# A change to a kernel

A Trainium2 kernel in Tile. Each change is traced through the code before it is run; then its result is given, and at the end why.

## The reference

~~~python
import math
import jax
import jax.numpy as jnp
from jax import lax
import numpy as np
D_MODEL = 2048
BATCH = 1
SEQ = 256
DEPTH = 1
DIFF_WIDTH = D_MODEL // 2
SB_WIDTH = D_MODEL - DIFF_WIDTH
DIFF_QK_DIM = 64
DIFF_V_DIM = 2 * DIFF_QK_DIM
DIFF_HEADS = DIFF_WIDTH // DIFF_V_DIM
SB_HEAD_DIM = 128
SB_HEADS = SB_WIDTH // SB_HEAD_DIM
D_FF = 4 * D_MODEL
ROPE_THETA = 500000.0
ROPE_FRACTION_DEN = 4
BLOCK_Q = 128
NORM_EPS = 1e-6
NEG_INF = -1e30
PROJ_SPLITS = (
    2 * DIFF_HEADS * DIFF_QK_DIM,
    2 * DIFF_HEADS * DIFF_QK_DIM,
    DIFF_HEADS * DIFF_V_DIM,
    SB_HEADS * SB_HEAD_DIM,
    SB_HEADS * SB_HEAD_DIM,
    SB_HEADS * SB_HEAD_DIM,
)
PROJ_WIDTH = sum(PROJ_SPLITS)
kernel_name = "hymba_diff_stickbreaking_hybrid"
def rmsnorm(x, g):
    xf = x.astype(jnp.float32)
    y = xf * lax.rsqrt(jnp.mean(jnp.square(xf), axis=-1, keepdims=True) + NORM_EPS)
    return (y * g.astype(jnp.float32)).astype(x.dtype)
def partial_rotary(x, pos):
    d = x.shape[-1]
    rot = d // ROPE_FRACTION_DEN
    half = rot // 2
    inv_freq = ROPE_THETA ** (-jnp.arange(0, rot, 2, dtype=jnp.float32) / rot)
    ang = pos.astype(jnp.float32)[:, None] * inv_freq[None, :]
    cos = jnp.cos(ang)[None, :, None, :]
    sin = jnp.sin(ang)[None, :, None, :]
    xr = x[..., :rot].astype(jnp.float32)
    x1, x2 = xr[..., :half], xr[..., half:]
    rotated = jnp.concatenate([x1 * cos - x2 * sin, x2 * cos + x1 * sin], axis=-1)
    return jnp.concatenate([rotated.astype(x.dtype), x[..., rot:]], axis=-1)
def to_blocks(a):
    b, s = a.shape[0], a.shape[1]
    return jnp.swapaxes(a.reshape(b, s // BLOCK_Q, BLOCK_Q, *a.shape[2:]), 0, 1)
def from_blocks(a):
    a = jnp.swapaxes(a, 0, 1)
    return a.reshape(a.shape[0], a.shape[1] * a.shape[2], *a.shape[3:])
def differential_attention(q1, q2, k1, k2, v, lam):
    s_len = q1.shape[1]
    key_pos = jnp.arange(s_len)
    scale = DIFF_QK_DIM ** -0.5
    def block(args):
        qb1, qb2, qpos = args
        causal = key_pos[None, :] <= qpos[:, None]
        def probs(qb, k):
            sc = jnp.einsum("bqhd,bkhd->bhqk", qb, k,
                            preferred_element_type=jnp.float32) * scale
            return jax.nn.softmax(jnp.where(causal, sc, NEG_INF), axis=-1)
        w = probs(qb1, k1) - lam * probs(qb2, k2)
        return jnp.einsum("bhqk,bkhd->bqhd", w.astype(v.dtype), v)
    qpos = jnp.arange(s_len).reshape(-1, BLOCK_Q)
    out = lax.map(block, (to_blocks(q1), to_blocks(q2), qpos))
    return from_blocks(out)
def stick_breaking_attention(q, k, v):
    s_len = q.shape[1]
    key_pos = jnp.arange(s_len)
    scale = SB_HEAD_DIM ** -0.5
    def block(args):
        qb, qpos = args
        strict = key_pos[None, :] < qpos[:, None]
        z = jnp.einsum("bqhd,bkhd->bhqk", qb, k,
                       preferred_element_type=jnp.float32) * scale
        log_beta = jax.nn.log_sigmoid(z)
        log_one_minus = jnp.where(strict, jax.nn.log_sigmoid(-z), 0.0)
        log_stick = lax.cumsum(log_one_minus, axis=3, reverse=True) - log_one_minus
        a = jnp.where(strict, jnp.exp(log_beta + log_stick), 0.0)
        return jnp.einsum("bhqk,bkhd->bqhd", a.astype(v.dtype), v)
    qpos = jnp.arange(s_len).reshape(-1, BLOCK_Q)
    out = lax.map(block, (to_blocks(q), qpos))
    return from_blocks(out)
def setup_inputs(seed: int = 0) -> dict:
    key = jax.random.key(seed)
    ks = jax.random.split(key, 16)
    f32 = jnp.float32
    def normal(k, shape, scale):
        return jax.random.normal(k, shape, f32) * scale
    return {
        "x": normal(ks[0], (BATCH, SEQ, D_MODEL), 1.0),
        "ln1": 1.0 + normal(ks[1], (DEPTH, D_MODEL), 0.02),
        "w_in": normal(ks[2], (DEPTH, D_MODEL, PROJ_WIDTH), D_MODEL ** -0.5),
        "lambda_q1": normal(ks[3], (DEPTH, DIFF_QK_DIM), 0.1),
        "lambda_k1": normal(ks[4], (DEPTH, DIFF_QK_DIM), 0.1),
        "lambda_q2": normal(ks[5], (DEPTH, DIFF_QK_DIM), 0.1),
        "lambda_k2": normal(ks[6], (DEPTH, DIFF_QK_DIM), 0.1),
        "diff_head_norm": 1.0 + normal(ks[7], (DEPTH, DIFF_V_DIM), 0.02),
        "sb_head_norm": 1.0 + normal(ks[8], (DEPTH, SB_HEAD_DIM), 0.02),
        "w_out": normal(ks[9], (DEPTH, DIFF_WIDTH + SB_WIDTH, D_MODEL), (DIFF_WIDTH + SB_WIDTH) ** -0.5),
        "ln2": 1.0 + normal(ks[10], (DEPTH, D_MODEL), 0.02),
        "w_mlp_in": normal(ks[11], (DEPTH, D_MODEL, D_FF), D_MODEL ** -0.5),
        "w_mlp_out": normal(ks[12], (DEPTH, D_FF, D_MODEL), 0.2 * D_FF ** -0.5),
        "ln_f": 1.0 + normal(ks[13], (D_MODEL,), 0.02),
    }
def reference(x, ln1, w_in, lambda_q1, lambda_k1, lambda_q2, lambda_k2,
              diff_head_norm, sb_head_norm, w_out, ln2, w_mlp_in, w_mlp_out, ln_f):
    b, s_len, _ = x.shape
    pos = jnp.arange(s_len)
    split_points = list(np.cumsum(PROJ_SPLITS)[:-1])
    for l in range(DEPTH):
        lam_init = 0.8 - 0.6 * math.exp(-0.3 * l)
        h = rmsnorm(x, ln1[l])
        proj = h @ w_in[l]
        dq, dk, dv, sq, sk, sv = jnp.split(proj, split_points, axis=-1)
        dq = dq.reshape(b, s_len, DIFF_HEADS, 2, DIFF_QK_DIM)
        dk = dk.reshape(b, s_len, DIFF_HEADS, 2, DIFF_QK_DIM)
        q1 = partial_rotary(dq[..., 0, :], pos)
        q2 = partial_rotary(dq[..., 1, :], pos)
        k1 = partial_rotary(dk[..., 0, :], pos)
        k2 = partial_rotary(dk[..., 1, :], pos)
        dv = dv.reshape(b, s_len, DIFF_HEADS, DIFF_V_DIM)
        lam = (jnp.exp(jnp.sum(lambda_q1[l].astype(jnp.float32) * lambda_k1[l].astype(jnp.float32)))
               - jnp.exp(jnp.sum(lambda_q2[l].astype(jnp.float32) * lambda_k2[l].astype(jnp.float32)))
               + lam_init)
        diff_out = differential_attention(q1, q2, k1, k2, dv, lam)
        diff_out = rmsnorm(diff_out, diff_head_norm[l]) * (1.0 - lam_init)
        sq = sq.reshape(b, s_len, SB_HEADS, SB_HEAD_DIM)
        sk = sk.reshape(b, s_len, SB_HEADS, SB_HEAD_DIM)
        sv = sv.reshape(b, s_len, SB_HEADS, SB_HEAD_DIM)
        sb_out = rmsnorm(stick_breaking_attention(sq, sk, sv), sb_head_norm[l])
        mixed = jnp.concatenate([diff_out.reshape(b, s_len, DIFF_WIDTH),
                                 sb_out.reshape(b, s_len, SB_WIDTH)], axis=-1)
        x = x + mixed @ w_out[l]
        h = rmsnorm(x, ln2[l])
        x = x + jnp.square(jax.nn.relu(h @ w_mlp_in[l])) @ w_mlp_out[l]
    return rmsnorm(x, ln_f)
_first_inputs = setup_inputs
def setup_inputs(seed=0):
    import zlib
    import numpy as np
    out = dict(_first_inputs(seed))
    spreads = {}
    factors = {'ln1': 2.785,
     'lambda_q1': 4.798,
     'lambda_k1': 3.482,
     'lambda_q2': 8.0,
     'diff_head_norm': 6.236,
     'sb_head_norm': 5.155,
     'ln2': 8.0,
     'ln_f': 2.775}
    for name, (base, spread) in spreads.items():
        noise = np.random.default_rng([zlib.crc32(name.encode()), seed]).standard_normal(out[name].shape)
        drawn = base * np.exp(spread * noise) if base else spread * noise
        out[name] = jnp.asarray(drawn.astype(out[name].dtype))
    for name, factor in factors.items():
        out[name] = (out[name] * factor).astype(out[name].dtype)
    return out
_narrow_inputs = setup_inputs
def setup_inputs(seed=0):
    out = dict(_narrow_inputs(seed))
    wider = {'lambda_q2': 12.0, 'diff_head_norm': 3.85, 'sb_head_norm': 3.8, 'ln_f': 3.12}
    for name, times in wider.items():
        mean = out[name].mean()
        out[name] = (mean + times * (out[name] - mean)).astype(out[name].dtype)
    return out
_drawn_inputs = setup_inputs
def setup_inputs(seed=0):
    import zlib
    import numpy as np
    out = dict(_drawn_inputs(seed))
    spreads = {}
    factors = {'lambda_q2': 6.33}
    for name, (base, spread) in spreads.items():
        noise = np.random.default_rng([zlib.crc32(name.encode()), seed]).standard_normal(out[name].shape)
        drawn = base * np.exp(spread * noise) if base else spread * noise
        out[name] = jnp.asarray(drawn.astype(out[name].dtype))
    for name, factor in factors.items():
        out[name] = (out[name] * factor).astype(out[name].dtype)
    return out
~~~

## The kernel

This version passes the check below. Parts that the changes do not touch are left out, as marked.

~~~python
import math
from collections import deque
from contextlib import ExitStack
import concourse.bass as bass
import concourse.tile as tile
from concourse import mybir
from concourse.masks import make_identity
from concourse._compat import with_exitstack
F32 = mybir.dt.float32
F32R = mybir.dt.float32r
BF16 = mybir.dt.bfloat16
AF = mybir.ActivationFunctionType
ALU = mybir.AluOpType
AX = mybir.AxisListType
PSUM = bass.MemoryType.PSUM
P = 128
S = 256
D = 2048
DFF = 4 * D
NT = S // P
KT = D // P
NB = 512
CK = 4
HK = 2
HG = 4
EPS = 1e-6
NEG = -1e30
BIG = 3.0e38
LAM_INIT = 0.8 - 0.6 * math.exp(-0.3 * 0)
# ... lines 30 to 52 left out
):
    nc = tc.nc
    nc.scalar.preload_act_table_set("natural_log_exp_and_others")
    cpool = ctx.enter_context(tc.tile_pool(name="cpool", bufs=1))
    wpool = ctx.enter_context(tc.tile_pool(name="wpool", bufs=W_BUFS))
    spool = ctx.enter_context(tc.tile_pool(name="spool", bufs=S_BUFS))
    apool = ctx.enter_context(tc.tile_pool(name="apool", bufs=16))
# ... lines 60 to 79 stand in the diff
    nc.gpsimd.memset(negtri, -1.0)
    nc.gpsimd.affine_select(out=negtri, in_=negtri, compare_op=ALU.is_ge, fill=0.0,
                            base=0, pattern=[[-1, P]], channel_multiplier=1)
# ... lines 83 to 99 stand in the diff
        vc = tiny.tile([P, n], F32, tag=f"vc{n}", name=f"vc_{name}")
        nc.vector.tensor_scalar_min(vc, v, BIG)
        lv = tiny.tile([P, n], F32, tag=f"lv{n}", name=f"lv_{name}")
        nc.scalar.activation(lv, vc, AF.Ln)
        r0 = tiny.tile([P, n], F32, tag=f"r0{n}", name=f"r0_{name}")
        nc.scalar.activation(r0, lv, AF.Exp, scale=-0.5)
        a = tiny.tile([P, n], F32, tag=f"a{n}", name=f"a_{name}")
        nc.vector.scalar_tensor_tensor(a, vc, -0.5, r0, op0=ALU.mult, op1=ALU.mult)
        nc.vector.tensor_tensor(a, a, r0, op=ALU.mult)
        nc.vector.scalar_tensor_tensor(a, a, 1.5, r0, op0=ALU.add, op1=ALU.mult)
        nc.vector.scalar_tensor_tensor(r, v, BIG, a, op0=ALU.is_le, op1=ALU.mult)
# ... lines 111 to 125 left out
    chunks = []
    def add_chunk(view, products, after=None, pools=None):
        c = len(chunks)
        chunks.append(view)
        nh = CK // HK
        for h in range(nh):
            jobs.append((c, h, products, after if h == nh - 1 else None, pools))
    wt = {}
    sp = {}
    state = {"dma": 0, "conv": 0, "job": 0}
    def issue_dma():
# ... lines 137 to 149 stand in the diff
        i = state["conv"]
        if i >= len(jobs):
            return
        c, h, _, _, pools = jobs[i]
        state["conv"] += 1
        if c is None:
            return
# ... lines 157 to 165 stand in the diff
            issue_dma()
    side = deque()
    hooks = {}
    def tick(n=2):
        for task in list(side)[:n]:
            try:
                next(task)
            except StopIteration:
                side.remove(task)
# ... lines 175 to 187 left out
    def products_acc(get_acc, act, k0, first, last):
        def f(h, wh, wl):
            acc = get_acc()
            for j in range(HK):
                kt = k0 + h * HK + j
                a = act(kt)
                for t in range(NT):
                    st = slice(t * P, (t + 1) * P)
                    s0 = first and h == 0 and j == 0
# ... lines 197 to 203 stand in the diff
    def act_xs(kt):
        return xs[kt // HK][:, kt % HK]
    def act_mix(kt):
        return mixT[kt // HK][:, kt % HK]
    ps_acc = ctx.enter_context(tc.tile_pool(name="ps_acc", bufs=4, space=PSUM))
    ps_tp = ctx.enter_context(tc.tile_pool(name="ps_tp", bufs=1, space=PSUM))
    attn = ExitStack()
# ... lines 211 to 226 stand in the diff
    def x_columns(nb):
        def f():
            for p2 in (2 * nb, 2 * nb + 1):
                pool, tag = ((ps_tp, "tp"), (ps_o, "o"))[p2 % 2]
                tp = pool.tile([P, HK * S], F32, tag=tag, name=f"xtp{p2}")
                for j in range(HK):
                    kt = p2 * HK + j
                    for t in range(NT):
# ... lines 235 to 241 stand in the diff
    def x_norm():
        for nb in range(4):
            for t in range(NT):
                sumsq(ss1[:, t, nb:nb + 1], xt[nb][:, t, :], f"x{nb}{t}")
        ss1t = tiny.tile([P, NT], F32, tag="sst", name="ss1t")
# ... lines 247 to 285 stand in the diff
                    nc.tensor.transpose(tp[:, hh * S + t * P:hh * S + (t + 1) * P],
                                        src[:, t, h * P:(h + 1) * P], ident)
            yield
            nc.vector.tensor_copy(dst[:, hp * 2:hp * 2 + 2, :],
                                  tp.rearrange("p (h s) -> p h s", h=2))
        grp[kind] = dst
    def finish_pair(o, g, kt2, name):
        ov = o.rearrange("p (g c) -> p g c", c=P)
        sq = ap_.tile([P, 4, P], F32, tag="sq", name=f"sq_{name}", bufs=1)
        nc.scalar.activation(sq, ov, AF.Square)
        ss = tiny.tile([P, 4], F32, tag="hss", name=f"hss_{name}")
# ... lines 297 to 303 stand in the diff
        for i in range(4):
            nc.tensor.transpose(tp[:, i * P:(i + 1) * P], on[:, i, :], ident)
        yield
        mixT[kt2] = apool.tile([P, HK, 2, S], F32R, tag="act", name=f"mixT{kt2}")
        split_pair(mixT[kt2], tp, g, False)
    def diff_task(gi):
        while f"dk{gi}" not in grp:
            yield
        qT, kT, v = grp[f"dq{gi}"], grp[f"dk{gi}"], grp[f"dv{gi}", "src"]
        for h in range(HG):
            nm = f"d{gi}{h}"
            sc = ps_sc.tile([P, 2, 512], F32, tag="sc", name=f"sc_{nm}")
            for m in range(2):
                dm = slice(m * 64, (m + 1) * 64)
                nc.tensor.matmul(sc[:, m, P:3 * P], identb, dmask, start=True, stop=False,
                                 skip_group_check=True)
                nc.tensor.matmul(sc[:, m, 0:S], qT[dm, h, P:S], kT[dm, h, 0:S],
                                 start=False, stop=False, skip_group_check=True)
                nc.tensor.matmul(sc[:, m, S:S + P], qT[dm, h, 0:P], kT[dm, h, 0:P],
                                 start=False, stop=True, skip_group_check=True)
            yield
# ... lines 325 to 331 stand in the diff
                for m in range(2):
                    nc.scalar.activation(e[:, m, segs[qt]], sc[:, m, segs[qt]], AF.Exp,
                                         bias=nm4[:, qt, m:m + 1],
                                         accum_out=es[:, qt, m:m + 1])
# ... lines 336 to 346 stand in the diff
            for i in range(3):
                nc.tensor.transpose(tp[:, i * P:(i + 1) * P], w[:, i * P:(i + 1) * P], ident)
            wT = ap_.tile([P, 3 * P], F32, tag="wT", name=f"wT_{nm}")
            nc.scalar.copy(wT, tp[:, :3 * P])
# ... lines 351 to 357 left out
    def pv_products(o, h, lhs0, lhs1, v):
        for qt, lhs in ((0, lhs0), (1, lhs1)):
            c0 = ((h % 2) * 2 + qt) * P
            for kb, l in enumerate(lhs):
                nc.tensor.matmul(o[:, c0:c0 + P], l, v[:, kb, h * P:(h + 1) * P],
                                 start=kb == 0, stop=kb == len(lhs) - 1)
    def sb_task(gi):
        while f"sk{gi}" not in grp:
            yield
        qT, kT = grp[f"sq{gi}"], grp[f"sk{gi}"]
        for hp in range(HG // 2):
            nm = f"s{gi}{hp}"
# ... lines 370 to 398 stand in the diff
            yield
# ... lines 400 to 410 stand in the diff
        def get_acc():
            if not acc:
                for t in range(NT):
                    acc[t] = ps_acc.tile([P, NB], F32, tag="acc", name=f"acc_{kind}{t}")
            return acc
        def after():
# ... lines 417 to 438 stand in the diff
        def f():
            if nb not in oacc:
                oacc[nb] = [ps_acc.tile([P, NB], F32, tag="acc", name=f"oacc{nb}{t}") for t in range(NT)]
            return oacc[nb]
        return f
    ss2 = cpool.tile([P, NT, 4], F32, name="ss2")
    xs2 = [None] * (KT // HK)
    def x2_task(nb):
        for p2 in range(nb * 2, nb * 2 + 2):
            tp = ps_tp.tile([P, HK * S], F32, tag="tp", name=f"x2tp{p2}")
            for j in range(HK):
                kt = p2 * HK + j
                for t in range(NT):
                    nc.tensor.transpose(tp[:, j * S + t * P:j * S + (t + 1) * P],
# ... lines 453 to 459 stand in the diff
                nc.vector.tensor_tensor(xt[nb][:, t, :], xt[nb][:, t, :], oacc[nb][t], op=ALU.add)
            side.append(x2_task(nb))
            for t in range(NT):
                sumsq(ss2[:, t, nb:nb + 1], xt[nb][:, t, :], f"x2{nb}{t}")
        return f
    def out_chunk(nb, c):
        view = w_out[0, c * CK * P:(c + 1) * CK * P, nb * NB:(nb + 1) * NB].rearrange("(k p) n -> p k n", p=P)
        last = c == KT // CK - 1
        add_chunk(view, products_acc(get_oacc(nb), act_mix, c * CK, c == 0, last),
                  oafter(nb) if last else None)
    for nb in (0, 1):
# ... lines 471 to 473 left out
    for nb in (0, 1):
        out_chunk(nb, KT // CK - 1)
    for nb in (2, 3):
        for c in range(KT // CK):
# ... lines 478 to 483 stand in the diff
        pool = mlp["ps"] if i < 3 else ps_acc
        return pool.tile([P, NB], F32, tag="acc", name=name)
    FQ = 4
    FG = DFF // FQ // NB
    aT = {}
    ss3 = cpool.tile([P, NT, 5], F32, name="ss3")
    rs2 = {}
# ... lines 491 to 516 stand in the diff
            if i % 2 == 0:
                pair = apool.tile([P, HK, 2, S], F32R, tag="act", name=f"aT{nm}")
                aT[q, kt // 2] = pair
            pair = aT[q, kt // 2]
            t1 = mlp["sb"].tile([P, S], F32, tag="t1", name=f"t1_{nm}")
            nc.scalar.copy(t1, acc[i][:, S:2 * S])
            s = mlp["sb"].tile([P, S], F32, tag="s", name=f"s_{nm}")
            nc.vector.tensor_tensor(s, acc[i][:, 0:S], t1, op=ALU.add)
            nc.vector.scalar_tensor_tensor(s, s, 0.0, s, op0=ALU.max, op1=ALU.mult)
            nc.scalar.copy(pair[:, i % 2, 0, :], s)
            nc.vector.tensor_tensor(pair[:, i % 2, 1, :], s, pair[:, i % 2, 0, :].bitcast(F32),
# ... lines 528 to 534 stand in the diff
            if not acc:
                for t in range(NT):
                    acc[t] = bank(f"ma{q}{nb}{t}")
            return acc
        def act(kt):
            return aT[q, kt // 2][:, kt % 2]
        def after():
            for t in range(NT):
                residual(nb, t, acc[t], slice(0, NB))
                if q == FQ - 1:
                    square_sum(nb, t, slice(0, NB), nb)
                    nc.vector.tensor_tensor(xt[nb][:, t, :], xt[nb][:, t, :],
                                            lnf_t[:, nb * NB:(nb + 1) * NB], op=ALU.mult)
        r0 = q * (DFF // FQ)
# ... lines 549 to 566 left out
        def first_token_tile(c):
            def f(h, wh, wl):
                kept[c * (CK // HK) + h] = (wh, wl)
                for j in range(HK):
                    passes(get_acc()[0], 0, slice(0, NB), c * CK + h * HK + j, (wh, wl))
# ... lines 572 to 579 stand in the diff
                cs = slice(hc * half, (hc + 1) * half)
# ... lines 581 to 589 stand in the diff
            add_chunk(views[c], first_token_tile(c), first_done if c == KT // CK - 1 else None,
                      (act_tag, act_tag) if c < 2 else None)
        for hc in range(2):
            jobs.append((None, 0, second_token_tile(hc), None, None))
    def residual(nb, t, acc, cs):
        y = xt[nb][:, t, cs]
        nc.vector.scalar_tensor_tensor(y, acc, rs2["r"][:, t:t + 1], y, op0=ALU.mult, op1=ALU.add)
    def square_sum(nb, t, cs, i):
# ... lines 598 to 620 stand in the diff
        for nb in range(4):
            out_group(q, nb)
    for _ in range(W_BUFS):
        issue_dma()
    run_jobs(n_out0)
    while any(m is None for m in mixT):
        tick()
    attn.close()
# ... lines 629 to 635 stand in the diff
    rr2 = cpool.tile([P, NT], F32, name="rr2")
    nc.vector.tensor_scalar(rr2, ss2t, 1.0 / D, EPS, op0=ALU.mult, op1=ALU.add)
    nc.vector.reciprocal(rr2, rr2)
    rs2["r"] = rr2
# ... lines 640 to 650 left out
def kernel(**inputs):
# ... lines 652 to 658 left out
    tensors = [(name, inputs[name]) for name in _INS] + [("rope", _rope_table())]
    for name, a in tensors:
        a = _np.ascontiguousarray(a)
        arrays[f"in_{name}_dram"] = a
        args.append(nc.dram_tensor(f"in_{name}_dram", a.shape, _mybir.dt.from_np(a.dtype), kind="ExternalInput").ap())
# ... lines 664 to 670 stand in the diff
    return got[0]
~~~

## The check

Each version is built for the chip and then run in the instruction-level simulator with its race detector on. The run must end, and the outputs must be finite and agree with the reference within bounds. A version can fail by a data race, a semaphore race, a deadlock, NaN or inf, wrong values, a read of memory that it has not written, or a refusal by the build. The simulator fills memory that was never written with NaN and refuses most reads of bytes that still belong to an earlier tile. Tile gives a tile its slot at its first write; tiles of one tag take their slots in the order in which the code first writes them, while other ready work may be reordered; a deadlock over slots is found when the kernel is built.

## Change 1, to the kernel above

~~~diff
--- before.py
+++ after.py
@@ -60,20 +60,25 @@
     tiny = ctx.enter_context(tc.tile_pool(name="tiny", bufs=4))
     x_v = x[0].rearrange("(t p) c -> p t c", p=P)
     xt = [cpool.tile([P, NT, NB], F32, tag=f"x{nb}", name=f"x{nb}") for nb in range(4)]
-    rows = cpool.tile([2 * KT + 2, P], F32, name="rows")
-    nc.scalar.dma_start(rows[0:KT, :], ln1[0].rearrange("(k p) -> k p", p=P))
-    nc.scalar.dma_start(rows[KT:2 * KT, :], ln2[0].rearrange("(k p) -> k p", p=P))
-    nc.scalar.dma_start(rows[2 * KT:2 * KT + 1, :], diff_head_norm)
-    nc.scalar.dma_start(rows[2 * KT + 1:2 * KT + 2, :], sb_head_norm)
+    rows1 = cpool.tile([KT, P], F32, name="rows1")
+    rows2 = cpool.tile([KT + 2, P], F32, name="rows2")
     lamv = cpool.tile([P, 4, 64], F32, name="lamv")
-    for i, l in enumerate((lambda_q1, lambda_k1, lambda_q2, lambda_k2)):
-        nc.gpsimd.dma_start(lamv[:, i, :], l[0].partition_broadcast(P))
     rope_t = cpool.tile([P, NT, 2, 16], F32, name="rope_t")
-    nc.gpsimd.dma_start(rope_t, rope)
+    def small_loads():
+        nc.sync.dma_start(rows2[0:KT, :], ln2[0].rearrange("(k p) -> k p", p=P))
+        nc.sync.dma_start(rows2[KT:KT + 1, :], diff_head_norm)
+        nc.sync.dma_start(rows2[KT + 1:KT + 2, :], sb_head_norm)
+        nc.sync.dma_start(rope_t, rope)
+        for i, l in enumerate((lambda_q1, lambda_k1, lambda_q2, lambda_k2)):
+            nc.sync.dma_start(lamv[:, i, :], l[0].partition_broadcast(P))
     ident = cpool.tile([P, P], F32, name="ident")
     make_identity(nc, ident)
     one_c = cpool.tile([P, 1], F32, name="one_c")
     nc.vector.memset(one_c, 1.0)
+    eps_c = cpool.tile([P, 1], F32, name="eps_c")
+    nc.vector.memset(eps_c, EPS)
+    three_c = cpool.tile([P, 1], F32, name="three_c")
+    nc.vector.memset(three_c, 3.0)
     identb = cpool.tile([P, P], BF16, name="identb")
     nc.gpsimd.tensor_copy(identb, ident)
     negtri = cpool.tile([P, P], F32, name="negtri")
@@ -83,17 +88,18 @@
     negone = cpool.tile([P, P], F32, name="negone")
     nc.gpsimd.memset(negone, -1.0)
     dmask = cpool.tile([P, 2 * P], BF16, name="dmask")
-    smask = cpool.tile([P, 3 * P], BF16, name="smask")
+    smask = cpool.tile([P, 2 * P], BF16, name="smask")
     nc.gpsimd.memset(dmask, 0.0)
     nc.gpsimd.memset(smask, 0.0)
     for seg in (0, 1):
         sl = dmask[:, seg * P:(seg + 1) * P]
         nc.gpsimd.affine_select(out=sl, in_=sl, compare_op=ALU.is_ge, fill=NEG,
                                 base=0, pattern=[[-1, P]], channel_multiplier=1)
-    for seg in (0, 2):
         sl = smask[:, seg * P:(seg + 1) * P]
         nc.gpsimd.affine_select(out=sl, in_=sl, compare_op=ALU.is_ge, fill=NEG,
                                 base=-1, pattern=[[1, P]], channel_multiplier=-1)
+    negtri_r = cpool.tile([P, P], F32R, name="negtri_r")
+    nc.vector.tensor_copy(negtri_r, negtri)
     def rsqrt_mean(ss, n, width, name, r):
         v = tiny.tile([P, n], F32, tag=f"v{n}", name=f"v_{name}")
         nc.vector.tensor_scalar(v, ss, 1.0 / width, EPS, op0=ALU.mult, op1=ALU.add)
@@ -137,13 +143,19 @@
         c = state["dma"]
         if c < len(chunks):
             t = wpool.tile([P, CK, NB], F32, tag="w", name=f"w{c}")
-            if c < len(xt):
-                nc.sync.dma_start(xt[c], x_v[:, :, c * NB:(c + 1) * NB])
-            if c < 2:
-                for h in range(0, CK, HK):
-                    nc.sync.dma_start(t[:, h:h + HK, :], chunks[c][:, h:h + HK, :])
+            if c == 0:
+                for h in range(2):
+                    cs = slice(h * S, (h + 1) * S)
+                    nc.sync.dma_start(xt[0][:, :, cs], x_v[:, :, cs])
+                    if h == 0:
+                        nc.sync.dma_start(rows1, ln1[0].rearrange("(k p) -> k p", p=P))
+                    nc.sync.dma_start(t[:, h * HK:(h + 1) * HK, :], chunks[0][:, h * HK:(h + 1) * HK, :])
             else:
+                if c < len(xt):
+                    nc.sync.dma_start(xt[c], x_v[:, :, c * NB:(c + 1) * NB])
                 nc.sync.dma_start(t, chunks[c])
+            if c == 1:
+                small_loads()
             wt[c] = t
             state["dma"] += 1
     def issue_conv():
@@ -157,9 +169,11 @@
         w = wt[c][:, h * HK:(h + 1) * HK, :]
         ph, pl = pools or ((spool, "wh"), (spool, "wl"))
         wh = ph[0].tile([P, HK, NB], F32R, tag=ph[1], name=f"wh{i}")
-        nc.scalar.copy(wh, w)
+        for j in (range(HK) if i == 0 else (slice(0, HK),)):
+            state["wh"] = nc.scalar.copy(wh[:, j], w[:, j])
         wl = pl[0].tile([P, HK, NB], F32R, tag=pl[1], name=f"wl{i}")
-        nc.vector.tensor_tensor(wl, w, wh.bitcast(F32), op=ALU.subtract)
+        for j in (range(HK) if i == 0 else (slice(0, HK),)):
+            state["wl"] = nc.vector.tensor_tensor(wl[:, j], w[:, j], wh[:, j].bitcast(F32), op=ALU.subtract)
         sp[i] = (wh, wl)
         if h == CK // HK - 1:
             del wt[c]
@@ -197,7 +211,22 @@
                     s1 = last and h == CK // HK - 1 and j == HK - 1
                     nc.tensor.matmul(acc[t], a[:, 0, st], wh[:, j, :], start=s0, stop=False)
                     nc.tensor.matmul(acc[t], a[:, 0, st], wl[:, j, :], start=False, stop=False)
-                    nc.tensor.matmul(acc[t], a[:, 1, st], wh[:, j, :], start=False, stop=s1)
+                    state["mm"] = nc.tensor.matmul(acc[t], a[:, 1, st], wh[:, j, :], start=False, stop=s1)
+        return f
+    def products_T(get_acc, act, k0, done):
+        def f(h, wh, wl):
+            acc = get_acc()
+            for i in range(NB // P):
+                fs = slice(i * P, (i + 1) * P)
+                for j in range(HK):
+                    kt = k0 + h * HK + j
+                    a = act(kt)
+                    nc.tensor.matmul(acc[i], wh[:, j, fs], a.rearrange("p a s -> p (a s)"),
+                                     start=kt == 0, stop=False, skip_group_check=True)
+                    state["mm"] = nc.tensor.matmul(acc[i][:, S:2 * S], wl[:, j, fs], a[:, 0, :],
+                                                   start=False, stop=kt == KT - 1, skip_group_check=True)
+                if kt == KT - 1:
+                    done(i)
         return f
     xs = [None] * (KT // HK)
     mixT = [None] * (KT // HK)
@@ -211,16 +240,20 @@
     ap_ = attn.enter_context(tc.tile_pool(name="attn", bufs=2))
     ps_sc = attn.enter_context(tc.tile_pool(name="ps_sc", bufs=1, space=PSUM))
     ps_o = attn.enter_context(tc.tile_pool(name="ps_o", bufs=1, space=PSUM))
-    gps = ps_sc.tile([P, 2 * KT + 2], F32, tag="sc", name="gps")
-    nc.tensor.transpose(gps, rows, ident[:2 * KT + 2, :2 * KT + 2])
-    gT = cpool.tile([P, 2 * KT + 2], F32, name="gT")
-    nc.vector.tensor_copy(gT, gps)
+    def norm_columns(rows, n, name):
+        gps = ps_sc.tile([P, n], F32, tag="sc", name=f"ps_{name}")
+        nc.tensor.transpose(gps, rows, ident[:n, :n])
+        g = cpool.tile([P, n], F32, name=name)
+        nc.vector.tensor_copy(g, gps)
+        return g
+    g1T = norm_columns(rows1, KT, "g1T")
+    g2T = {}
     ghd = cpool.tile([P, 1], F32, name="ghd")
-    ghs = gT[:, 2 * KT + 1:2 * KT + 2]
+    neglam = cpool.tile([P, 1], F32, name="neglam")
     ss1 = cpool.tile([P, NT, 4], F32, name="ss1")
     rstd1 = cpool.tile([P, NT], F32, name="rstd1")
     rstd_dq = cpool.tile([P, NT], F32, name="rstd_dq")
-    rstd_sq = cpool.tile([P, NT], F32, name="rstd_sq")
+    rstd_row = {k: cpool.tile([P, S], F32, name=f"rstd_row_{k}") for k in ("sq", "sk")}
     def sumsq(dst, src, name):
         junk = cpool.tile([P, NB], F32, tag="junk", name=f"junk_{name}")
         nc.scalar.activation(junk, src, AF.Square, accum_out=dst)
@@ -235,7 +268,7 @@
                         nc.tensor.transpose(tp[:, j * S + t * P:j * S + (t + 1) * P],
                                             xt[nb][:, t, (kt % 4) * P:(kt % 4 + 1) * P], ident)
                 xs[p2] = apool.tile([P, HK, 2, S], F32R, tag="act", name=f"xs{p2}")
-                split_pair(xs[p2], tp, gT[:, p2 * HK:(p2 + 1) * HK], True)
+                split_pair(xs[p2], tp, g1T[:, p2 * HK:(p2 + 1) * HK], True)
         return f
     for nb in range(4):
         hooks[max(0, 2 * nb - 1)] = x_columns(nb)
@@ -247,39 +280,53 @@
         nc.vector.tensor_reduce(ss1t, ss1, axis=AX.X, op=ALU.add)
         rsqrt_mean(ss1t, NT, D, "rstd1", rstd1)
         nc.vector.tensor_scalar_mul(rstd_dq, rstd1, 64.0 ** -0.5)
-        nc.vector.tensor_scalar_mul(rstd_sq, rstd1, 128.0 ** -0.5)
-        nc.vector.tensor_scalar_mul(ghd, gT[:, 2 * KT:2 * KT + 1], 1.0 - LAM_INIT)
-    hooks[6] = x_norm
-    lamp = cpool.tile([P, 2, 64], F32, name="lamp")
-    nc.vector.tensor_tensor(lamp, lamv[:, 0::2, :], lamv[:, 1::2, :], op=ALU.mult)
-    lams = cpool.tile([P, 2], F32, name="lams")
-    nc.vector.tensor_reduce(lams, lamp, axis=AX.X, op=ALU.add)
-    lame = cpool.tile([P, 2], F32, name="lame")
-    nc.scalar.activation(lame, lams, AF.Exp)
-    neglam = cpool.tile([P, 1], F32, name="neglam")
-    nc.vector.scalar_tensor_tensor(neglam, lame[:, 1:2], -LAM_INIT, lame[:, 0:1],
-                                   op0=ALU.add, op1=ALU.subtract)
+        dg = ap_.tile([P, NT, P], F32, tag="on", name="rstd_diag", bufs=1)
+        for t in range(NT):
+            nc.vector.tensor_scalar_mul(dg[:, t, :], ident, rstd1[:, t:t + 1])
+        rp = ps_sc.tile([P, S], F32, tag="sc", name="rstd_row_ps")
+        nc.tensor.matmul(rp, negone, dg.rearrange("p t s -> p (t s)"), start=True, stop=True)
+        nc.vector.tensor_scalar_mul(rstd_row["sk"], rp, -1.0)
+        nc.vector.tensor_scalar_mul(rstd_row["sq"], rp, -(128.0 ** -0.5))
+    def parameters():
+        g = norm_columns(rows2, KT + 2, "g2T")
+        g2T[0] = g
+        nc.vector.tensor_scalar_mul(ghd, g[:, KT:KT + 1], 1.0 - LAM_INIT)
+        lamp = cpool.tile([P, 2, 64], F32, name="lamp")
+        nc.vector.tensor_tensor(lamp, lamv[:, 0::2, :], lamv[:, 1::2, :], op=ALU.mult)
+        lams = cpool.tile([P, 2], F32, name="lams")
+        nc.vector.tensor_reduce(lams, lamp, axis=AX.X, op=ALU.add)
+        lame = cpool.tile([P, 2], F32, name="lame")
+        nc.scalar.activation(lame, lams, AF.Exp)
+        nc.vector.scalar_tensor_tensor(neglam, lame[:, 1:2], -LAM_INIT, lame[:, 0:1],
+                                       op0=ALU.add, op1=ALU.subtract)
+    def x_norm_parameters():
+        with ExitStack() as st:
+            st.enter_context(tc.issue_after(state["wh"].ins))
+            st.enter_context(tc.issue_after(state["wl"].ins))
+            st.enter_context(tc.issue_after(state["mm"].ins))
+            x_norm()
+            parameters()
+    hooks[6] = x_norm_parameters
     grp = {}
-    def prep_task(kind, blk, scale):
+    def prep_task(kind):
         src = grp[kind, "src"]
-        if kind[0] == "d":
-            v = src.rearrange("p t (g c) -> p t g c", c=64)
-            cs = rope_t[:, :, 0:1, :]
-            sn = rope_t[:, :, 1:2, :]
-            ro = ap_.tile([P, NT, 8, 16], F32, tag="ro", name=f"ro_{blk}", bufs=1)
-            rs = ap_.tile([P, NT, 8, 16], F32, tag="rs", name=f"rs_{blk}", bufs=1)
-            for t in range(NT):
-                nc.vector.tensor_tensor(ro[:, t, :, 0:8], v[:, t, :, 8:16],
-                                        sn[:, t, :, 0:8].broadcast_to([P, 8, 8]), op=ALU.mult)
-                nc.vector.tensor_tensor(ro[:, t, :, 8:16], v[:, t, :, 0:8],
-                                        sn[:, t, :, 8:16].broadcast_to([P, 8, 8]), op=ALU.mult)
-                nc.vector.tensor_tensor(rs[:, t], v[:, t, :, 0:16],
-                                        cs[:, t].broadcast_to([P, 8, 16]), op=ALU.mult)
-                nc.vector.tensor_tensor(v[:, t, :, 0:16], ro[:, t], rs[:, t], op=ALU.add)
-            yield
-        dst = ap_.tile([P, HG, S], F32, tag="qkT", name=f"T_{blk}", bufs=4)
+        v = src.rearrange("p t (g c) -> p t g c", c=64)
+        cs = rope_t[:, :, 0:1, :]
+        sn = rope_t[:, :, 1:2, :]
+        ro = ap_.tile([P, NT, 8, 16], F32, tag="ro", name=f"ro_{kind}", bufs=1)
+        rs = ap_.tile([P, NT, 8, 16], F32, tag="rs", name=f"rs_{kind}", bufs=1)
+        for t in range(NT):
+            nc.vector.tensor_tensor(ro[:, t, :, 0:8], v[:, t, :, 8:16],
+                                    sn[:, t, :, 0:8].broadcast_to([P, 8, 8]), op=ALU.mult)
+            nc.vector.tensor_tensor(ro[:, t, :, 8:16], v[:, t, :, 0:8],
+                                    sn[:, t, :, 8:16].broadcast_to([P, 8, 8]), op=ALU.mult)
+            nc.vector.tensor_tensor(rs[:, t], v[:, t, :, 0:16],
+                                    cs[:, t].broadcast_to([P, 8, 16]), op=ALU.mult)
+            nc.vector.tensor_tensor(v[:, t, :, 0:16], ro[:, t], rs[:, t], op=ALU.add)
+        yield
+        dst = ap_.tile([P, HG, S], F32, tag="qkT", name=f"T_{kind}", bufs=4)
         for hp in range(HG // 2):
-            tp = ps_tp.tile([P, 2 * S], F32, tag="tp", name=f"tp_{blk}_{hp}")
+            tp = ps_tp.tile([P, 2 * S], F32, tag="tp", name=f"tp_{kind}_{hp}")
             for hh in range(2):
                 h = hp * 2 + hh
                 for t in range(NT):
@@ -297,7 +344,7 @@
         nc.vector.tensor_reduce(ss, sq, axis=AX.X, op=ALU.add)
         r = tiny.tile([P, 4], F32, tag="hr", name=f"hr_{name}")
         rsqrt_mean(ss, 4, P, name, r)
-        on = ap_.tile([P, 4, P], F32, tag="on", name=f"on_{name}")
+        on = ap_.tile([P, 4, P], F32, tag="on", name=f"on_{name}", bufs=1)
         nc.vector.tensor_tensor(on, ov, r.unsqueeze(2).broadcast_to([P, 4, P]), op=ALU.mult)
         yield
         tp = ps_tp.tile([P, 2 * S], F32, tag="tp", name=f"mtp_{name}")
@@ -325,7 +372,7 @@
             nm4 = tiny.tile([P, 2, 2], F32, tag="nmax", name=f"nmax_{nm}")
             nc.vector.tensor_reduce(nm4[:, 1, :], sc[:, :, 0:S], axis=AX.X, op=ALU.max, negate=True)
             nc.vector.tensor_reduce(nm4[:, 0, :], sc[:, :, S:S + P], axis=AX.X, op=ALU.max, negate=True)
-            e = ap_.tile([P, 2, 3 * P], F32, tag="e", name=f"e_{nm}")
+            e = ap_.tile([P, 2, 3 * P], F32, tag="e", name=f"e_{nm}", bufs=3)
             es = tiny.tile([P, 2, 2], F32, tag="es", name=f"es_{nm}")
             segs = {1: slice(0, S), 0: slice(S, S + P)}
             for qt in (1, 0):
@@ -336,11 +383,11 @@
             er = tiny.tile([P, 2, 2], F32, tag="er", name=f"er_{nm}")
             nc.vector.reciprocal(er, es)
             nc.vector.tensor_scalar_mul(er[:, :, 1], er[:, :, 1], neglam)
-            w = ap_.tile([P, 3 * P], F32, tag="w", name=f"pw_{nm}")
+            w = e[:, 0, :]
             for qt in (1, 0):
                 s = segs[qt]
-                nc.vector.tensor_scalar_mul(w[:, s], e[:, 1, s], er[:, qt, 1:2])
-                nc.vector.scalar_tensor_tensor(w[:, s], e[:, 0, s], er[:, qt, 0:1], w[:, s],
+                nc.vector.tensor_scalar_mul(e[:, 1, s], e[:, 1, s], er[:, qt, 1:2])
+                nc.vector.scalar_tensor_tensor(w[:, s], w[:, s], er[:, qt, 0:1], e[:, 1, s],
                                                op0=ALU.mult, op1=ALU.add)
             yield
             tp = ps_tp.tile([P, 2 * S], F32, tag="tp", name=f"wtp_{nm}")
@@ -370,29 +417,34 @@
             sc = ps_sc.tile([P, 2, 512], F32, tag="sc", name=f"sc_{nm}")
             for hh in range(2):
                 h = hp * 2 + hh
-                nc.tensor.matmul(sc[:, hh, :3 * P], identb, smask, start=True, stop=False,
+                nc.tensor.matmul(sc[:, hh, P:3 * P], identb, smask, start=True, stop=False,
                                  skip_group_check=True)
-                nc.tensor.matmul(sc[:, hh, 0:S], kT[:, h, 0:P], qT[:, h, 0:S],
-                                 start=False, stop=False, skip_group_check=True)
-                nc.tensor.matmul(sc[:, hh, S:S + P], kT[:, h, P:S], qT[:, h, P:S],
-                                 start=False, stop=False, skip_group_check=True)
+                for i, (kb, qt) in enumerate(((0, 1), (0, 0), (1, 1))):
+                    nc.tensor.matmul(sc[:, hh, i * P:(i + 1) * P], kT[:, h, kb * P:(kb + 1) * P],
+                                     qT[:, h, qt * P:(qt + 1) * P],
+                                     start=False, stop=False, skip_group_check=True)
             yield
             z = sc[:, :, :3 * P]
-            t = ap_.tile([P, 2, 3 * P], F32, tag="e", name=f"t_{nm}")
+            t = ap_.tile([P, 2, 3 * P], F32, tag="e", name=f"t_{nm}", bufs=3)
             nc.scalar.activation(t, z, AF.Abs)
             nc.scalar.activation(t, t, AF.Exp, scale=-1.0)
             nc.scalar.activation(t, t, AF.Ln, bias=one_c)
             nc.vector.scalar_tensor_tensor(t, z, 0.0, t, op0=ALU.max, op1=ALU.add)
+            th = ap_.tile([P, 2, 3 * P], F32R, tag="th", name=f"th_{nm}", bufs=1)
+            tl = ap_.tile([P, 2, 3 * P], F32R, tag="tl", name=f"tl_{nm}", bufs=1)
+            nc.scalar.copy(th, t)
+            nc.vector.tensor_tensor(tl, t, th.bitcast(F32), op=ALU.subtract)
+            yield
             yield
             for hh in range(2):
-                nc.tensor.matmul(sc[:, hh, 0:S], negtri, t[:, hh, 0:S],
+                nc.tensor.matmul(sc[:, hh, 0:P], negone, t[:, hh, 2 * P:3 * P],
                                  start=False, stop=False, skip_group_check=True)
-                nc.tensor.matmul(sc[:, hh, S:S + P], negtri, t[:, hh, S:S + P],
+                nc.tensor.matmul(sc[:, hh, 0:3 * P], negtri_r, th[:, hh, :],
                                  start=False, stop=False, skip_group_check=True)
-                nc.tensor.matmul(sc[:, hh, P:S], negone, t[:, hh, S:S + P],
+                nc.tensor.matmul(sc[:, hh, 0:3 * P], negtri_r, tl[:, hh, :],
                                  start=False, stop=True, skip_group_check=True)
             yield
-            a = ap_.tile([P, 2, 3 * P], F32, tag="a", name=f"a_{nm}")
+            a = ap_.tile([P, 2, 3 * P], F32, tag="e", name=f"a_{nm}", bufs=3)
             nc.scalar.activation(a, z, AF.Exp)
             while (f"sv{gi}", "src") not in grp:
                 yield
@@ -400,11 +452,33 @@
             v = grp[f"sv{gi}", "src"]
             o = ps_o.tile([P, 512], F32, tag="o", name=f"o_{nm}")
             for hh in range(2):
-                pv_products(o, hp * 2 + hh, [a[:, hh, 0:P]], [a[:, hh, P:S], a[:, hh, S:S + P]], v)
-            yield
-            yield from finish_pair(o, ghs, KT // HK // 2 + (gi * HG + hp * 2) // 2, nm)
+                pv_products(o, hp * 2 + hh, [a[:, hh, P:2 * P]], [a[:, hh, 0:P], a[:, hh, 2 * P:3 * P]], v)
+            yield
+            yield from finish_pair(o, g2T[0][:, KT + 1:KT + 2], KT // HK // 2 + (gi * HG + hp * 2) // 2, nm)
     cols = {"dq": 0, "dk": 1024, "dv": 2048, "sq": 3072, "sk": 4096, "sv": 5120}
     order = [f"{k}{g}" for g2 in ("d", "s") for g in range(2) for k in (g2 + "q", g2 + "k", g2 + "v")]
+    def proj_T_block(kind):
+        c0 = cols[kind[:2]] + int(kind[2]) * NB
+        acc = {}
+        dst = {}
+        def get_acc():
+            if not acc:
+                for i in range(HG):
+                    acc[i] = ps_acc.tile([P, NB], F32, tag="acc", name=f"acc_{kind}{i}")
+                dst[0] = ap_.tile([P, HG, S], F32, tag="qkT", name=f"T_{kind}", bufs=4)
+            return acc
+        def done(i):
+            t1 = ap_.tile([P, S], F32, tag="t1", name=f"t1_{kind}{i}", bufs=1)
+            nc.scalar.copy(t1, acc[i][:, S:2 * S])
+            nc.vector.tensor_tensor(t1, acc[i][:, 0:S], t1, op=ALU.add)
+            nc.vector.tensor_tensor(dst[0][:, i, :], t1, rstd_row[kind[:2]], op=ALU.mult)
+        def after():
+            grp[kind] = dst[0]
+            if kind[1] == "k":
+                side.append(sb_task(int(kind[2])))
+        for c in range(KT // CK):
+            view = w_in[0, c * CK * P:(c + 1) * CK * P, c0:c0 + NB].rearrange("(k p) n -> p k n", p=P)
+            add_chunk(view, products_T(get_acc, act_xs, c * CK, done), after if c == KT // CK - 1 else None)
     def proj_block(kind):
         c0 = cols[kind[:2]] + int(kind[2]) * NB
         acc = {}
@@ -417,22 +491,20 @@
             isv = kind[1] == "v"
             dst = ap_.tile([P, NT, NB], F32, tag="v" if isv else "qk", name=f"src_{kind}",
                            bufs=2)
-            sc_ = rstd1 if kind[1] != "q" else (rstd_dq if kind[0] == "d" else rstd_sq)
+            sc_ = rstd_dq if kind[1] == "q" else rstd1
             for t in range(NT):
                 nc.scalar.activation(dst[:, t, :], acc[t], AF.Copy, scale=sc_[:, t:t + 1])
             grp[kind, "src"] = dst
             if not isv:
-                side.append(prep_task(kind, kind, None))
+                side.append(prep_task(kind))
             if kind[:2] == "dv":
                 side.append(diff_task(int(kind[2])))
-            if kind[:2] == "sk":
-                side.append(sb_task(int(kind[2])))
         for c in range(KT // CK):
             view = w_in[0, c * CK * P:(c + 1) * CK * P, c0:c0 + NB].rearrange("(k p) n -> p k n", p=P)
             add_chunk(view, products_acc(get_acc, act_xs, c * CK, c == 0, c == KT // CK - 1),
                       after if c == KT // CK - 1 else None)
     for kind in order:
-        proj_block(kind)
+        (proj_T_block if kind[:2] in ("sq", "sk") else proj_block)(kind)
     n_proj = len(jobs)
     oacc = {}
     def get_oacc(nb):
@@ -453,7 +525,7 @@
                                         xt[nb][:, t, (kt % 4) * P:(kt % 4 + 1) * P], ident)
             yield
             xs2[p2] = apool.tile([P, HK, 2, S], F32R, tag="act", name=f"xs2_{p2}")
-            split_pair(xs2[p2], tp, gT[:, KT + p2 * HK:KT + (p2 + 1) * HK], True)
+            split_pair(xs2[p2], tp, g2T[0][:, p2 * HK:(p2 + 1) * HK], True)
     def oafter(nb):
         def f():
             for t in range(NT):
@@ -478,6 +550,10 @@
             out_chunk(nb, c)
     n_out = len(jobs)
     mlp = {"n": 0}
+    def act_xs2(kt):
+        while xs2[kt // HK] is None:
+            tick()
+        return xs2[kt // HK][:, kt % HK]
     def bank(name):
         i = mlp["n"] % 7
         mlp["n"] += 1
@@ -491,26 +567,11 @@
     def in_group(q, g):
         f0 = (q * FG + g) * NB
         acc = {}
-        def products(c):
-            def f(h, wh, wl):
-                if not acc:
-                    for i in range(4):
-                        acc[i] = bank(f"ia{q}{g}{i}")
-                for i in range(4):
-                    fs = slice(i * P, (i + 1) * P)
-                    for j in range(HK):
-                        kt = c * CK + h * HK + j
-                        while xs2[kt // HK] is None:
-                            tick()
-                        a = xs2[kt // HK][:, kt % HK]
-                        last = kt == KT - 1
-                        nc.tensor.matmul(acc[i], wh[:, j, fs], a.rearrange("p a s -> p (a s)"),
-                                         start=kt == 0, stop=False, skip_group_check=True)
-                        nc.tensor.matmul(acc[i][:, S:2 * S], wl[:, j, fs], a[:, 0, :],
-                                         start=False, stop=last, skip_group_check=True)
-                    if kt == KT - 1:
-                        evacuate(i)
-            return f
+        def get_acc():
+            if not acc:
+                for i in range(NB // P):
+                    acc[i] = bank(f"ia{q}{g}{i}")
+            return acc
         def evacuate(i):
             nm = f"{q}{g}{i}"
             kt = g * 4 + i
@@ -528,7 +589,7 @@
                                     op=ALU.subtract)
         for c in range(KT // CK):
             view = w_mlp_in[0, c * CK * P:(c + 1) * CK * P, f0:f0 + NB].rearrange("(k p) n -> p k n", p=P)
-            add_chunk(view, products(c))
+            add_chunk(view, products_T(get_acc, act_xs2, c * CK, evacuate))
     def out_group(q, nb):
         acc = {}
         def get_acc():
@@ -572,8 +633,9 @@
             return f
         def first_done():
             residual(nb, 0, acc[0], slice(0, NB))
+            base = square_base(0, nb)
             square_sum(nb, 0, slice(0, NB), nb)
-            finish_tokens(0)
+            finish_tokens(0, base)
         def second_token_tile(hc):
             def f(h, wh, wl):
                 o = acc[1] if hc == 0 else bank("ma_last")
@@ -581,9 +643,11 @@
                 for kt in range(KT):
                     passes(o[:, :half], 1, cs, kt, kept[kt // HK])
                 residual(nb, 1, o[:, :half], cs)
+                if hc == 1:
+                    base = square_base(1, nb + 1)
                 square_sum(nb, 1, cs, nb + hc)
                 if hc == 1:
-                    finish_tokens(1)
+                    finish_tokens(1, base)
             return f
         act_tag = (apool, "act")
         for c in range(KT // CK):
@@ -598,23 +662,41 @@
         y = xt[nb][:, t, cs]
         junk = cpool.tile([P, NB], F32, tag="junk", name=f"junk3{nb}{t}{i}")
         nc.scalar.activation(junk[:, cs], y, AF.Square, accum_out=ss3[:, t, i:i + 1])
-    def finish_tokens(t):
-        n = 4 + t
-        sst = tiny.tile([P, 1], F32, tag="sst1", name=f"sst3{t}")
-        nc.vector.tensor_reduce(sst, ss3[:, t, 0:n], axis=AX.X, op=ALU.add)
+    def square_base(t, n):
+        b = tiny.tile([P, 1], F32, tag="sqb", name=f"sqb{t}")
+        nc.vector.tensor_reduce(b, ss3[:, t, 0:n], axis=AX.X, op=ALU.add)
+        return b
+    def finish_tokens(t, base):
+        last = ss3[:, t, 3 + t:4 + t]
+        vm = tiny.tile([P, 1], F32, tag="fvm", name=f"fvm{t}")
+        nc.vector.tensor_scalar(vm, last, base, BIG, op0=ALU.add, op1=ALU.min)
+        lv = tiny.tile([P, 1], F32, tag="flv", name=f"flv{t}")
+        nc.scalar.activation(lv, vm, AF.Ln, bias=eps_c, scale=1.0 / D)
+        r0 = tiny.tile([P, 1], F32, tag="fr0", name=f"fr0{t}")
+        nc.scalar.activation(r0, lv, AF.Exp, scale=-0.5)
+        v = tiny.tile([P, 1], F32, tag="fv", name=f"fv{t}")
+        nc.vector.tensor_scalar(v, vm, 1.0 / D, EPS, op0=ALU.mult, op1=ALU.add)
+        ok = tiny.tile([P, 1], F32, tag="fok", name=f"fok{t}")
+        nc.vector.tensor_scalar(ok, vm, BIG, -0.5, op0=ALU.is_lt, op1=ALU.mult)
+        a = tiny.tile([P, 1], F32, tag="fa", name=f"fa{t}")
+        nc.vector.tensor_tensor(a, v, r0, op=ALU.mult)
+        nc.vector.scalar_tensor_tensor(a, a, r0, three_c, op0=ALU.mult, op1=ALU.subtract)
         rf = cpool.tile([P, 1], F32, tag=f"rf{t}", name=f"rf{t}")
-        rsqrt_mean(sst, 1, D, f"rf{t}", rf)
+        nc.vector.scalar_tensor_tensor(rf, a, r0, ok, op0=ALU.mult, op1=ALU.mult)
         o_v = out[0, t * P:(t + 1) * P, :]
-        for nb in (3, 1, 0, 2):
-            y = xt[nb][:, t, :]
-            cs = slice(nb * NB, (nb + 1) * NB)
+        h = NB // 2
+        pieces = [(nc.vector, 0, 0, h), (nc.scalar, 1, 0, NB), (nc.vector, 0, h, NB), (nc.vector, 2, 0, NB),
+                  (nc.vector, 3, 0, NB)]
+        for eng, nb, c0, c1 in pieces:
+            y = xt[nb][:, t, c0:c1]
+            cs = slice(nb * NB + c0, nb * NB + c1)
             if nb == 3:
                 nc.vector.scalar_tensor_tensor(y, y, rf, lnf_t[:, cs], op0=ALU.mult, op1=ALU.mult)
-            elif nb == 1:
+            elif eng is nc.scalar:
                 nc.scalar.activation(y, y, AF.Copy, scale=rf)
             else:
                 nc.vector.tensor_scalar_mul(y, y, rf)
-            (nc.scalar if nb == 1 else nc.sync).dma_start(o_v[:, cs], y)
+            (nc.scalar if eng is nc.scalar else nc.sync).dma_start(o_v[:, cs], y)
     for q in range(FQ):
         for g in range(FG):
             in_group(q, g)
@@ -629,7 +711,7 @@
     mlp["sb"] = ctx.enter_context(tc.tile_pool(name="mlp_sb", bufs=3))
     mlp["ps"] = ctx.enter_context(tc.tile_pool(name="mlp_ps", bufs=3, space=PSUM))
     lnf_t = mlp["sb"].tile([P, D], F32, tag="lnf", name="lnf_t", bufs=1)
-    nc.gpsimd.dma_start(lnf_t, ln_f.partition_broadcast(P))
+    nc.sync.dma_start(lnf_t, ln_f.partition_broadcast(P))
     run_jobs(n_out)
     ss2t = cpool.tile([P, NT], F32, name="ss2t")
     nc.vector.tensor_reduce(ss2t, ss2, axis=AX.X, op=ALU.add)
@@ -664,7 +746,7 @@
     for i, (shape, dtype) in enumerate(_OUTS):
         dt = _mybir.dt.from_np(_np.dtype(dtype))
         args.append(nc.dram_tensor(f"out_{i}_dram", shape, dt, kind="ExternalOutput").ap())
-    with _tile.TileContext(nc) as tc:
+    with _tile.TileContext(nc, schedule_with_timeline_sim=True) as tc:
         tile_hybrid_layer(tc, *args)
     r = _run(nc, [arrays], core_ids=[0])
     got = tuple(r.results[0][f"out_{i}_dram"] for i in range(len(_OUTS)))
~~~

### Trace

1. Hunks in order.
- - Constants and small loads: `rows` becomes `rows1`/`rows2`; the gpsimd and scalar loads move to `nc.sync`, that of `ln1` inside `issue_dma` and the others inside `small_loads`; adds `eps_c`, `three_c`, `negtri_r`; `smask` shrinks to 2P.
- `issue_dma`: chunk 0 and `xt[0]` load by halves; `small_loads()` runs at c == 1.
- `issue_conv`: job 0 converts per j; handles are kept in `state`.
- `products_T`: new, shared by sq, sk and the MLP input.
- `norm_columns`, `x_norm`, `parameters`: tag "sc" PSUM, tag "on", `rstd_row`.
- `prep_task`: rotary kinds only. `finish_pair`: "on" has bufs=1.
- `diff_task`: `w` aliases `e[:, 0, :]`, "e" has bufs=3.
- `sb_task`: segments reordered, th/tl split, `a` moved to tag "e".
- `proj_T_block`; final norm; output pieces; `lnf_t` on sync; timeline scheduling.

2. Loads. At c=0, h=0 takes columns 0:256 and chunk rows k 0:2; h=1 takes 256:512 and k 2:4. Both tiles are complete. At c=1..3 `xt[c]` loads whole. `rows2` is filled 0:16, 16 and 17, which is all 18 rows; `lamv` gets i=0..3. Their readers sit in `parameters()`, reached from hook 6, after the initial `for _ in range(W_BUFS): issue_dma()`. W_BUFS is left out, but chunk 1 must have been issued before job 2 can be converted, so the writers come first. These are plain copies without a cast, which SP may issue.

3. `norm_columns(rows1, KT, "g1T")`: [16,128] with a 16x16 identity gives [128,16]. `g1T[:, p2*2:(p2+1)*2]` reaches column 16 at p2=7. `g2T` has columns 0..15 for ln2, 16 for the diff norm, 17 for the sb norm; `KT:KT+1` and `KT+1:KT+2` match. `g2T[0]` is set at hook 6 and read only in later tasks.

4. Are the two `rstd_row` tiles distinct in the bufs=1 pool? Their `name=` differs and no tag is given. If the default tag were the shared variable name, the second would wait on the first's late readers and deadlock. The builder's treatment of an explicit name is not printed; that stays as a small residual risk.

5. Row scale. `dg[k, t, f] = ident * rstd1[k, t]`; the matmul with `negone` gives -rstd for token t*128+f on every partition; multiplying by -1 and by -(128^-0.5) restores the sign. The moving width is 256 and the output 1 KiB, one bank. VectorE reads a single PSUM input.

6. `issue_after`: the edges point at instructions already traced (`wh`, `wl`, `mm` from jobs near 6), one per engine. Those need slots freed by products of early jobs, and dq0's evacuation, which needs `rstd_dq`, comes at job 7. Block dk0 has two other acc banks. No cycle appears in the printed part; `run_jobs` is left out.

7. `products_T`, i=0: kt=0 starts over the full 512 columns, clearing the bank's bits and setting all columns; the `wl` product then adds into S:2S. A middle kt adds to both. At kt=15 `done(i)` follows. The Trainium skill's PSUM page says `first_mm` clears the whole bank over the written quadrants, and each acc[i] owns its own bank. `done` copies the upper half to SBUF first, so its adds take one PSUM input. Feature block i is head i, as HG=4 and head width 128. `evacuate` carries the MLP path unchanged.

8. `sb` scores. The mask start covers P:3P and clears the bank, so columns 0:P are overwritten by the first product (kb 0, qt 1), which needs no mask. Segments 1 and 2 are the diagonals; `smask` keeps q-k-1 >= 0, the strict rule. Masked z of -1e30 gives t = 0.

9. Suffix sum. `negtri` is -1 where k >= m, so z - sum of t over k >= m is log_beta plus log_stick. Segment 0 also needs all t of kb 1 for qt 1, which is `t[:, hh, 2P:3P]`, correct. th+tl reproduces t, and -1 is exact in `negtri_r`. Both fp32r operands have fp32r tiles. `pv_products`: qt 0 uses P:2P; qt 1 uses 0:P and 2P:3P with kb 0, 1. Correct.

10. Does `a` in tag "e" make a slot cycle? `sc` has one buffer. If another task writes its `sc` between sb's `sc` and `a`, its `e` or `t` would precede `a` in tag order while waiting for `a`'s read of z. That is a real cycle, so overlap decides. From `sc` to `a` an sb pair takes four yields. The second sb pair follows the first inside one task. diff1 starts after dv1 (job 47) and sb0 after sk0 (job 63). Four diff heads take roughly 18 yields, the final ones being `finish_pair` without `sc` or `e`; the last `sc` falls near the thirteenth. With one tick per job there is no overlap. sb0 stalls until sv0 (job 71) but has by then traced `a`; its second pair needs about ten more, ending before sk1 at job 87. The tick rate and lines 351 to 357 are left out, so this closes only conditionally.

11. "qkT" with four slots: dq0, dk0, dq1, dk1, then sq0 reuses dq0's, released by diff0. diff0 needs nothing from sq0. sq1 waits on diff1, which is likewise independent. "on" with one slot: successive pairs are already ordered by the single `o` bank, and the transposes that release it depend on no later "on".

12. diff alias: e[:,1] is scaled in place, then w = w*er0 + e1, with segments disjoint. The transposes read w afterwards. `e` lives until then; at most two tasks are active under `[:n]`.

13. Space. attn: e +3, a -6, w -3, on -2, th/tl +6, t1 +1 KiB, so about -1; cpool grows near 3 KiB. The total cannot be formed. PSUM remains 4+1+2+1 banks.

14. Final norm. vm = min(last+base, BIG); a = v*r0*r0 - 3; rf = a*r0*(-0.5), the Newton step, with 0 when vm reaches BIG. With nb=3, t=0: base sums 0..2, last is 3. t=1: base is taken at hc=1 over 0..3, last is 4; index 3 was written at hc=0. Pieces cover nb 0 in halves, 1, 2, 3; lnf enters nb 3 only there, as the others were multiplied earlier.

15. Weighing. The arithmetic, operands and first writers all check. The riskiest access is `a` in tag "e" against the single `sc`; it holds as long as diff1's last `sc` precedes sb0, which the block order dv1, sq0, sk0 supports. The forecast is a pass, with a build deadlock as the main alternative.

Verdict before the run: it passes the check (chance of passing: 68 in 100).

### Result

The version produced NaN or inf.

~~~text
NonfiniteError: ps_g1T_130 has 2048 nan elements, 100%
~~~

## Trying a fix

The message names `ps_g1T`, the PSUM tile of `norm_columns(rows1, KT, "g1T")`; 2048 is 128 x 16, its whole extent. `rows1` is written only by the DMA in `issue_dma` at `c == 0`, and the first printed call of that comes in the `W_BUFS` loop, far below. The change moved the load there but left the transpose where the pools open. Tile keeps conflicting accesses in program order, so the transpose read a never-written tile, NaN throughout, and the load came after the read. The repair must trace `norm_columns` after the load and before `x_columns` runs. Placing it between the loop and `run_jobs(n_out0)` does both and keeps the load's place behind the first half of `xt[0]`. `rows2`, `lamv` and `rope_t` are read from hook 6 or later, after `small_loads`.

~~~diff
--- before.py
+++ after.py
@@ -247,5 +247,4 @@
         nc.vector.tensor_copy(g, gps)
         return g
-    g1T = norm_columns(rows1, KT, "g1T")
     g2T = {}
     ghd = cpool.tile([P, 1], F32, name="ghd")
@@ -705,4 +704,5 @@
     for _ in range(W_BUFS):
         issue_dma()
+    g1T = norm_columns(rows1, KT, "g1T")
     run_jobs(n_out0)
     while any(m is None for m in mixT):
~~~

The transpose now follows the `rows1` load, and `x_columns` looks up `g1T` only when a hook calls it, after the assignment. The `ps_g1T` tile stays the first user of tag "sc", and no tile is added. The failing version reached the simulator, so its slots had passed the build, and the move hardly disturbs their order. The remaining risk is a later fault that the early NaN hid, in the split stick-breaking sums or the final norm; a pass is likely. Chance of passing: 83 in 100.

The patched version passed the check.

The run confirms the cause: the patched version passes, though it was not run on a chip. The patch cures the fault, since the gains now come from the loaded `ln1`, and it gives up no part of the change. One statement of the try is false: the loop does not hold "the first printed call". An `issue_dma()` already stands above `side = deque()`. It is in the body of `issue_conv`, whose callers stand in left-out lines. The cause does not turn on it: every printed call that leads to `add_chunk` runs below the old place of the transpose, so `chunks` was still empty there and `issue_dma` would have loaded nothing.

## Why change 1 failed

Tile takes dependencies from the access history in traced order, so a load traced after a read is ordered behind that read and cannot feed it. Before the change, the four `rows` loads were straight-line code above the transpose, which protected it.

The fault is real on a chip too: the kernel would use whatever SBUF held as the `ln1` gains.

The trace in hindsight. Step 3 went wrong. It took `norm_columns(rows1, KT, "g1T")` and checked only the shape, [16,128] to [128,16], and the column slices. Step 2 established load-before-read for `rows2` and `lamv`, whose readers sit behind hook 6, but did not ask it of `rows1`, whose reader stood at function level and not within a hook.

Step 15's claim that "first writers all check" is therefore false.

The code behind the conditional risks of step 4 (`rstd_row` names) and step 10 (`a` in tag "e") is unchanged in the patched version, which passed, so neither was a fault under this check.

To carry over. When a load moves from straight-line setup into a function called later, find the call of that function that issues the load and compare its place in traced order with every reader of the tile, including readers left at function level.
